# A change to a kernel

A Trainium2 kernel in raw Bass. Each change is traced through the code before it is run; then its result is given, and at the end why.

## The inputs

From the reference program:

~~~python
D_MODEL = 1024
BATCH = 1
SEQ = 256
DEPTH = 1
DEC_BATCH = 8
DEC_SEQ = 8
PAST_LEN = 2048
PAGE_SIZE = 128
SSD_INNER = 2 * D_MODEL
SSD_HEAD_DIM = 64
SSD_HEADS = SSD_INNER // SSD_HEAD_DIM
SSD_STATE = 128
SSD_GROUPS = 4
SSD_HPG = SSD_HEADS // SSD_GROUPS
CONV_K = 4
CONV_DIM = SSD_INNER + 2 * SSD_GROUPS * SSD_STATE
SSD_CHUNK = 128
GLA_HEADS = 4
GLA_KEY_DIM = D_MODEL // 2
GLA_VAL_DIM = D_MODEL
GLA_DK = GLA_KEY_DIM // GLA_HEADS
GLA_DV = GLA_VAL_DIM // GLA_HEADS
GLA_GATE_RANK = 16
GLA_TAU = 16.0
GLA_CHUNK = 64
N_EXPERTS = 16
N_EXPERT_GROUPS = 4
EXPERTS_PER_GROUP = N_EXPERTS // N_EXPERT_GROUPS
TOP_K = 2
EXPERT_FF = D_MODEL // 2
EPS = 1e-6
IN_SIZES = (SSD_INNER, CONV_DIM, SSD_HEADS, GLA_KEY_DIM, GLA_KEY_DIM, GLA_VAL_DIM, GLA_VAL_DIM,
            GLA_GATE_RANK, D_MODEL, D_MODEL)
IN_DIM = sum(IN_SIZES)
IN_OFFSETS = tuple(int(o) for o in np.cumsum(IN_SIZES)[:-1])
kernel_name = "hybrid_ssd_gla_moe_adaln_step"
~~~

The reference program's inputs, by name, type and shape:

~~~text
x_prompt: float32 [1, 256, 1024]
x_sample: float32 [8, 8, 1024]
c_prompt: float32 [1, 1024]
c_sample: float32 [8, 1024]
state_conv: float32 [1, 8, 3, 3072]
state_ssm: float32 [1, 8, 32, 64, 128]
state_gla: float32 [1, 8, 4, 128, 256]
w_ada: float32 [1, 1024, 6144]
b_ada: float32 [1, 6144]
norm1_w: float32 [1, 1024]
w_in: float32 [1, 1024, 10288]
conv_w: float32 [1, 4, 3072]
conv_b: float32 [1, 3072]
dt_bias: float32 [1, 32]
a_log: float32 [1, 32]
d_skip: float32 [1, 32]
ssd_norm_w: float32 [1, 2048]
w_ssd_br: float32 [1, 2048, 1024]
gla_gate_up: float32 [1, 16, 512]
gla_gate_b: float32 [1, 512]
gla_norm_w: float32 [1, 256]
w_gla_br: float32 [1, 1024, 1024]
merge_b: float32 [1, 2048]
w_out: float32 [1, 1024, 1024]
norm2_w: float32 [1, 1024]
w_router: float32 [1024, 16]
router_bias: float32 [16]
w_exp_gate: float32 [1, 16, 1024, 512]
w_exp_up: float32 [1, 16, 1024, 512]
w_exp_down: float32 [1, 16, 512, 1024]
final_norm_w: float32 [1024]
~~~

## The kernel

This version passes the check below. Parts that the changes do not touch are left out, as marked.

~~~python
from contextlib import ExitStack
import numpy as np
import concourse.bass as bass
from concourse import mybir
ALU = mybir.AluOpType
ACT = mybir.ActivationFunctionType
AX = mybir.AxisListType
F32 = mybir.dt.float32
U8 = mybir.dt.uint8
P = 128
D = 1024
KT = D // P
NP_, NS, ST = 256, 8, 8
NSAMP = NS * ST
T = NP_ + NSAMP
NSEQ = 1 + NS
HEADS, HD, NSTATE, GROUPS = 32, 64, 128, 4
PAIRS = HEADS // 2
PPG = PAIRS // GROUPS
GH, GDK, GDV = 4, 128, 256
RANK = 16
CONVK = 4
NX, NBC = 16, 8
NCONV = NX + NBC
E, EG, EPG, FF = 16, 4, 4, 512
# ... lines 26 to 36 left out
MASKED = LEVELS[2:]
# ... lines 38 to 43 left out
C_ID, C_U, C_R, C_ONE, C_CM, C_DM, C_RS, C_US, C_RSS, C_SEQ, C_PR = 0, 128, 256, 384, 512, 832, 1152, 1472, 1536, 1600, 1608
# ... lines 45 to 80 left out
def build(nc, d):
    ctx = ExitStack()
    with ctx:
        def sb(name, shape, dt=F32):
            return ctx.enter_context(nc.sbuf_tensor(name, shape, dt))
        def sem(name):
            return ctx.enter_context(nc.semaphore(name))
        ring = sb("ring", [P, R, CH])
        cst = sb("cst", [P, NC])
        lvw = sb("lvw", [P, len(MASKED) * T // 4], mybir.dt.int32)
        lvm = lvw[:, :].bitcast(U8).rearrange("p (l t) -> p l t", t=T)
# ... lines 92 to 108 left out
        cvs = sb("cvs", [P, NCONV, NS * 3])
        ncv = sb("ncv", [P, NCONV, NSEQ * 3])
        wdt = sb("wdt", [P, KT, HEADS])
        wgl = sb("wgl", [P, KT, RANK])
        gup = sb("gup", [RANK, 512])
        glr = sb("glr", [RANK, T])
        dtb = sb("dtb", [P, HEADS])
        aex = sb("aex", [P, HEADS])
# ... lines 117 to 120 left out
            def take(self, *dims, part=P):
                n = int(np.prod(dims))
                a = self.region[0:part, self.at:self.at + n]
                self.at += n
                assert self.at <= self.width, (self.at, self.width)
                if len(dims) == 2:
                    a = a.rearrange("p (a b) -> p a b", a=dims[0])
                if len(dims) == 3:
                    a = a.rearrange("p (a b c) -> p a b c", a=dims[0], b=dims[1])
                return a
# ... lines 131 to 148 left out
        gax = tmpx.take(GH, T)
        vst = tmpx.take(2, T)
# ... lines 151 to 161 stand in the diff
        pre = sb("pre", [P, 32 * 3 * 3 + 32 * 4 + 256 + 2 * T + 256])
        prc = Carve(pre, 32 * 9 + 128 + 256 + 2 * T + 256)
        dtx = prc.take(3, HEADS)
        dta = prc.take(3, HEADS)
        csT = prc.take(3, HEADS)
        wdec = prc.take(4, HEADS)
        EB = prc.take(NS, HEADS)
        dtm = prc.take(NS, HEADS)
        csF = prc.take(T)
# ... lines 171 to 205 left out
        wr = sb("wr", [P, KT, E])
        rb = sb("rb", [P, E])
# ... lines 208 to 228 left out
        ident = cst[:, C_ID:C_ID + P]
        upper = cst[:, C_U:C_U + P]
        after = cst[:, C_R:C_R + P]
# ... lines 232 to 242 left out
        TT = [(0, P, P), (P, 2 * P, P), (NP_, T, NSAMP)]
        s_first = sem("s_first")
        s_used = sem("s_used")
# ... lines 246 to 251 stand in the diff
        s_silc = sem("s_silc")
        s_nsq = sem("s_nsq")
# ... lines 254 to 276 left out
        s_kdm = sem("s_kdm")
        s_kdt = sem("s_kdt")
        s_kdc = sem("s_kdc")
        s_o = sem("s_o")
        s_oc = sem("s_oc")
        s_gs = sem("s_gs")
        s_gsa = sem("s_gsa")
        s_gpf = sem("s_gpf")
# ... lines 285 to 290 left out
        s_ncv = sem("s_ncv")
# ... lines 292 to 297 left out
        s_csa = sem("s_csa")
        s_btr = sem("s_btr")
        s_btc = sem("s_btc")
        s_cb = sem("s_cb")
# ... lines 302 to 308 stand in the diff
        s_L = sem("s_L")
        s_Lx = sem("s_Lx")
        s_M = sem("s_M")
        s_y = sem("s_y")
        s_yv = sem("s_yv")
# ... lines 314 to 322 left out
        s_set = sem("s_set")
# ... lines 324 to 417 left out
        def _(sp):
# ... lines 419 to 422 left out
            def gla_in(hd):
                if hd:
                    sp.wait_ge(s_o, hd)
                    sp.wait_ge(s_gsa, 8 * hd)
                sp.dma_start(sgi, d["sg"][hd]).then_inc(s_sgi, 16)
            def gla_out(hd, bp):
                sp.wait_ge(s_gsa, 8 * hd + 2 * bp + 2)
# ... lines 430 to 433 left out
            def ssd_in(q):
                if q >= 2:
                    sp.wait_ge(s_y, q - 1)
                    sp.wait_ge(s_sm, q - 1)
                else:
# ... lines 439 to 444 stand in the diff
                sp.wait_ge(s_pfc, q + 1)
                sp.dma_start(d["ssm_p"][q], fin2[:, q % 2]).then_inc(s_pf_out[q % 2], 16)
# ... lines 447 to 449 left out
            for s in range(N2 + LEAD):
# ... lines 451 to 455 left out
                for hd in range(GH):
# ... lines 457 to 461 left out
                    if x == F_SLOT[hd] + 4:
                        gla_out(hd, 3)
# ... lines 464 to 469 stand in the diff
            for q in range(PAIRS):
# ... lines 471 to 476 stand in the diff
            while nxt < C_GLA + R:
                load(nxt)
# ... lines 479 to 513 left out
            for t, (c0, c1, rows) in enumerate(TT):
                sp.wait_ge(s_f, t + 1)
                sp.dma_start(d["y"][c0:c1, :], hT[0:rows, t, :]).then_inc(s_out, 16)
            sp.wait_ge(s_out, 16 * 4)
            sp.wait_ge(s_pst, 16 * GH)
            for i in range(2):
                sp.wait_ge(s_sout[i], 16 * (PAIRS // 2))
                sp.wait_ge(s_pf_out[i], 16 * (PAIRS // 2))
                sp.wait_ge(s_sgo[i], 16 * 8)
        @block.tensor
        def _(pe):
# ... lines 525 to 543 left out
            def ada_turn(c, out):
                pe.wait_ge(s_adc, c + 1)
                for half in range(2):
                    mm = pe.transpose(out[:, half * NSEQ:(half + 1) * NSEQ], adaS[:, c % 2, half * P:half * P + P],
                                      ident[0:NSEQ, 0:NSEQ])
                mm.then_inc(s_adt, 1)
            def norm_sums(n, src):
                pe.wait_ge(s_nsq, n)
                for k in range(KT):
                    mm = pe.matmul(b[0][:, 0:T], ones, src[:, k, :], start=(k == 0), stop=(k == KT - 1))
# ... lines 554 to 558 left out
            for c in range(9):
# ... lines 560 to 564 left out
                    pe.wait_ge(s_ld0, 16 * 3)
                    ada_turn(c - 1, b[5][:, 2 * NSEQ * (c - 1):2 * NSEQ * c])
# ... lines 567 to 573 stand in the diff
            proj(0)
            pe.wait_ge(s_glrc, 1)
            for hd in range(GH):
                if hd >= 2:
                    pe.wait_ge(s_gxv, hd - 1)
                pe.matmul(b[2 + hd % 2][:, 0:T], gup[:, hd * P:hd * P + P], glr[:, :],
                          start=True, stop=True).then_inc(s_gate, 1)
            for g in range(1, 17):
# ... lines 582 to 584 left out
                if v >= 0:
# ... lines 586 to 588 left out
                    for t, (c0, c1, rows) in enumerate(TT):
                        mm = pe.transpose(b[4][0:rows, t * P:t * P + P], vst[:, v % 2, c0:c1], ident)
                    mm.then_inc(s_vtr, 1)
            def level(j):
# ... lines 593 to 606 left out
                for c0, c1, rows in TT[:3 if size <= ST else 2]:
                    mm = pe.matmul(bank[0:rows, c0:c1], left[:, c0:c1], right[:, c0:c1], start=True, stop=True)
                mm.then_inc(s_gp, 1)
            def kd_turn(hd):
                pe.wait_ge(s_kdm, 2 * hd + 1)
# ... lines 612 to 615 left out
                for t, (c0, c1, rows) in enumerate(TT):
                    mm = pe.transpose(b[4][0:rows, t * P:t * P + P], kd[:, c0:c1], ident)
                mm.then_inc(s_kdt, 1)
            def gla_o(hd):
                a = att[:, hd % 2, :]
                pe.wait_ge(s_gcp, NL * (hd + 1))
                pe.wait_ge(s_kdm, 2 * hd + 2)
# ... lines 623 to 627 left out
                for v in range(2):
# ... lines 629 to 633 left out
                    pe.matmul(o[:, NP_:T], vT[0:NSAMP, 2, cols], a[0:NSAMP, NP_:T], start=True, stop=True)
                    for s in range(NS):
                        mm = pe.matmul(o[:, NP_ + ST * s:NP_ + ST * s + ST], sgi[:, s, v * P:v * P + P],
# ... lines 637 to 639 left out
            def gla_state(hd, bp):
                pe.wait_ge(s_kdc, 2 * hd + 2)
                if bp:
                    pe.wait_ge(s_gsa, 8 * hd + 2 * bp)
# ... lines 644 to 646 left out
                mm.then_inc(s_gs, 1)
            def gla_prompt(hd):
                pe.wait_ge(s_gsa, 8 * hd + 8)
                for t in range(2):
                    mm = pe.matmul(b[4][:, 0:GDV], kdT[:, t, :], vT[:, t, hd * GDV:(hd + 1) * GDV],
# ... lines 652 to 657 stand in the diff
                        mm = pe.matmul(b[0][0:rows, t * HEADS:(t + 1) * HEADS], hF[:, k, c0:c1], wdt[:, k, :],
                                       start=(k == 0), stop=(k == KT - 1))
                mm.then_inc(s_dtp, 1)
            def sums():
# ... lines 662 to 673 left out
                pe.matmul(b[2][0:HEADS, 0:P], dta[:, 0, :], upper, start=True, stop=True)
                pe.matmul(b[2][0:HEADS, P:2 * P], dta[:, 1, :], upper, start=True, stop=True)
                pe.matmul(b[2][0:HEADS, NP_:T], dta[0:NSAMP, 2, :], upper_s, start=True, stop=True).then_inc(s_cs, 1)
            def b_turn(t):
                c0, c1, rows = TT[t]
# ... lines 679 to 683 left out
                for g in range(GROUPS):
                    mm = pe.transpose(b[0][0:rows, g * P:g * P + P], bcF[:, g, c0:c1], ident)
                mm.then_inc(s_btr, 1)
            def cb(g):
# ... lines 688 to 692 left out
                for c0, c1, rows in TT:
                    pe.matmul(b[3][0:rows, c0:c1], bcF[:, g, c0:c1], bcF[:, 4 + g, c0:c1], start=True, stop=True)
                pe.matmul(b[3][:, T:T + P], bcF[:, g, 0:P], bcF[:, 4 + g, P:2 * P],
                          start=True, stop=True).then_inc(s_cb, 1)
            for s in range(N2):
                if True:
# ... lines 699 to 731 left out
                    if s in (25, 26):
                        pe.wait_ge(s_osq, 1)
                        if s == 25:
                            pe.wait_ge(s_csa, 4)
# ... lines 736 to 745 left out
            for q in range(PAIRS):
# ... lines 747 to 751 left out
                for t, (c0, c1, rows) in enumerate(TT):
                    mm = pe.transpose(b[0][0:rows, t * P:t * P + P], xsF[:, q, c0:c1], ident)
                mm.then_inc(s_xt, 1)
# ... lines 755 to 767 stand in the diff
                x_, xd = xdt[:, q % 2], xdd[:, q % 2]
                pe.wait_ge(s_xdt, 2 * q + 2)
                if q:
                    pe.wait_ge(s_yv, 3 * q - 1)
                else:
                    pe.wait_ge(s_gpfc, GH)
                for j in range(2):
# ... lines 775 to 781 stand in the diff
                for s in range(NS):
# ... lines 783 to 789 stand in the diff
                pe.wait_ge(s_bm, g + 1)
                for half in range(2):
# ... lines 792 to 811 left out
            def y_sums():
                pe.wait_ge(s_sa, 2 * PAIRS)
                pe.wait_ge(s_pfc, PAIRS)
# ... lines 815 to 819 left out
            def tile(w, half, src, k0, first, last):
                for k in range(KT):
                    mm = pe.matmul(pj[half][:, 0:T], w[:, k, half * P:half * P + P], src[:, k0 + k, :],
# ... lines 823 to 885 left out
            for n in range(12):
# ... lines 887 to 889 left out
                for k in range(4):
                    f = 4 * (n % 2) + k
                    if n < 6:
                        c0, c1, rows = TT[n // 2]
# ... lines 894 to 938 left out
            with pe.Else():
# ... lines 940 to 976 left out
                for t, (c0, c1, rows) in enumerate(TT):
                    for half in range(2):
# ... lines 979 to 981 left out
                        for k in range(4):
                            mm = pe.transpose(b[n % 2][0:rows, k * P:k * P + P], yacc[:, 4 * half + k, c0:c1], ident)
# ... lines 984 to 992 left out
        def level_of(j):
            hd, lv = divmod(j, NL)
            size = LEVELS[lv]
            return hd, lv, size, NP_ if size > ST else T
        def seqs(a):
            return a[:, NP_:T].rearrange("p (s t) -> p s t", t=ST)
        @block.scalar
        def _(act):
# ... lines 1001 to 1011 stand in the diff
            def root(n):
                act.wait_ge(s_nss, n)
                act.activation(rst[:, :], b[0][:, 0:T], ACT.Sqrt, bias=eps, scale=1.0 / D).then_inc(s_nsd, 1)
            def shift(n, base):
                for k in range(KT):
                    act.wait_ge(s_hk, KT * (n - 1) + k + 1)
                    act.activation(hF[:, k, 0:NP_], hF[:, k, 0:NP_], ACT.Identity,
                                   bias=mod[:, base + k, 0:1]).then_inc(s_mp, 1)
            def ada_copy(c, src):
                act.wait_ge(s_used, c + 1 if c < 8 else C_P2 + 2 * (c - 8) + 2)
                if c >= 2:
                    act.wait_ge(s_adt, c - 1)
# ... lines 1024 to 1033 stand in the diff
            def evac(g):
                tile_done(act, g)
                src = pj[g % 2][:, 0:T]
                if g < 4:
                    act.activation(qF[:, g, :], src, ACT.Copy, scale=float(GDK) ** -0.5).then_inc(s_ev, 1)
                elif g < 8:
                    act.activation(kF[:, g - 4, :], src, ACT.Copy).then_inc(s_ev, 1)
                elif g < 16:
                    if g >= 10:
                        act.wait_ge(s_vtr, g - 9)
                    act.activation(vst[:, g % 2, :], src, ACT.Copy).then_inc(s_ev, 1)
                elif g < 24:
                    act.activation(rF[:, g - 16, :], src, ACT.Copy).then_inc(s_ev, 1)
                elif g < 48:
                    ct = g - 24
                    if ct >= 2:
                        act.wait_ge(s_cvd, 5 * (ct - 1))
                        act.wait_ge(s_ncv, 2 * (ct - 1))
                    row = ext[:, ct % 2, :]
                    act.activation(row[:, 3:S0], src[:, 0:NP_], ACT.Copy)
                    act.activation(row[:, S0:EXTW].rearrange("p (s t) -> p s t", t=SW)[:, :, 3:SW], seqs(src),
                                   ACT.Copy).then_inc(s_ev, 1)
                elif g < 64:
                    if g == 48:
                        act.wait_ge(s_kdm, 8)
                        act.wait_ge(s_o, GH)
                        act.wait_ge(s_gpf, GH)
                        act.wait_ge(s_oss, GH)
                    act.activation(zF[:, g - 48, :], src, ACT.Copy).then_inc(s_ev, 1)
                elif g < 72:
                    if g == 64:
                        act.wait_ge(s_onv, 14)
                    act.activation(rF[:, g - 64, :], src, ACT.Copy).then_inc(s_ev, 1)
                else:
                    t = g - 72
                    act.activation(gbF[:, t, :], src, ACT.Sigmoid,
# ... lines 1070 to 1074 left out
            act.activation(gax, gax, ACT.Exp, scale=-1.0).then_inc(s_gxa, 1)
# ... lines 1076 to 1079 left out
            for s in range(N2):
                for j in (2 * s, 2 * s + 1):
                    if j < NL * GH and j % NL:
                        hd, lv, size, n = level_of(j)
                        act.wait_ge(s_ge, 8 * hd + lv)
                        act.activation(ebuf[:, j % 2, 0:n], ebuf[:, j % 2, 0:n], ACT.Exp,
                                       scale=1.0 / TAU).then_inc(s_gexp, 1)
                if s in F_SLOT:
                    hd = F_SLOT.index(s)
                    act.wait_ge(s_kde, hd + 1)
                    act.activation(ekd, ekd, ACT.Exp, scale=1.0 / TAU).then_inc(s_kdx, 1)
                    if hd:
                        act.wait_ge(s_kdm, 2 * hd)
                        act.wait_ge(s_gsa, 8 * hd)
                    act.activation(eg, gF[:, hd, NP_:T], ACT.Exp, scale=1.0 / TAU).then_inc(s_kdx, 1)
# ... lines 1095 to 1097 left out
                for hd in range(GH):
# ... lines 1099 to 1102 left out
                    if s == F_SLOT[hd] + 4:
                        act.wait_ge(s_gpf, hd + 1)
# ... lines 1105 to 1112 left out
                if s == 21:
# ... lines 1114 to 1116 left out
                    act.activation(dta, dta, ACT.Exp, scale=-1.0).then_inc(s_dta, 1)
                    act.wait_ge(s_dta, 3)
                    act.activation(dta, dta, ACT.Ln, bias=1.0).then_inc(s_dta, 1)
                if s == 23:
# ... lines 1121 to 1123 left out
                    act.activation(wdec[:, 0:3, :], b[1][:, 96:192].rearrange("p (a b) -> p a b", a=3),
                                   ACT.Exp).then_inc(s_csa, 1)
                    act.activation(wdec[0:NSAMP, 3, :], b[1][0:NSAMP, 192:224], ACT.Exp).then_inc(s_csa, 1)
# ... lines 1127 to 1132 stand in the diff
                    act.wait_ge(s_btr, t + 1)
                    act.activation(bT[0:rows, t, :], b[0][0:rows, :], ACT.Copy).then_inc(s_btc, 1)
                if s == 28:
                    act.wait_ge(s_onv, 4)
# ... lines 1137 to 1153 stand in the diff
                act.wait_ge(s_pf, q + 1)
                if q >= 2:
# ... lines 1156 to 1161 left out
            act.wait_ge(s_y, PAIRS)
            act.wait_ge(s_sm, PAIRS)
            for i in range(2):
                act.wait_ge(s_sout[i], 16 * (PAIRS // 2))
# ... lines 1166 to 1176 left out
                act.wait_ge(s_mxv, 24 + 3 * t + 3)
                act.activation(hF[:, t, :], x2[:, t, :], ACT.Square).then_inc(s_sq, 1)
# ... lines 1179 to 1185 stand in the diff
            for n in range(6):
                t, half = divmod(n, 2)
# ... lines 1188 to 1191 left out
            for n in range(12):
# ... lines 1193 to 1195 left out
                dst = xT[:, t] if n < 6 else wT if n < 8 else gT[:, t - 4]
                act.activation(dst[0:rows, half * 512:half * 512 + 512], (b[4], b[5], pj[0], pj[1])[n % 4][0:rows, :],
                               ACT.Copy).then_inc(s_tmc, 1)
            with act.If(few(act)):
# ... lines 1200 to 1218 left out
                for t, (c0, c1, rows) in enumerate(TT):
# ... lines 1220 to 1246 left out
            for t, (c0, c1, rows) in enumerate(TT):
# ... lines 1248 to 1252 left out
                               scale=1.0 / D).then_inc(s_fsd, 1)
        @block.gpsimd
# ... lines 1255 to 1261 stand in the diff
                    if j < NL * GH and j % NL:
                        hd, lv, size, n = level_of(j)
# ... lines 1264 to 1273 left out
                if s in F_SLOT:
# ... lines 1275 to 1279 left out
                    pool.tensor_tensor(kd, kF[:, hd, :], ekd, ALU.mult).then_inc(s_kdm, 1)
                    pool.wait_ge(s_kdx, 2 * hd + 2)
                    pool.tensor_tensor(qg, qF[:, hd, NP_:T], eg, ALU.mult).then_inc(s_kdm, 1)
                ct = s - 8
                if 0 <= ct < NCONV:
# ... lines 1285 to 1288 left out
                    pool.tensor_copy(row[:, :, 0:3], cvs[:, c, :].rearrange("p (s t) -> p s t", t=3)).then_inc(s_pre_x, 1)
                ct = s - 9
                if 0 <= ct < NCONV:
# ... lines 1292 to 1294 left out
                    pool.tensor_copy(ncv[:, c, 0:3], row[:, S0 - 3:S0]).then_inc(s_ncv, 1)
                    pool.tensor_copy(ncv[:, c, 3:27].rearrange("p (s t) -> p s t", t=3),
                                     row[:, S0:EXTW].rearrange("p (s t) -> p s t", t=SW)[:, :, SW - 3:SW]).then_inc(s_ncv, 1)
                if s == 22:
                    pool.wait_ge(s_dtv, 4)
                    pool.tensor_tensor(dtm[0:NSAMP], dta[0:NSAMP, 2:3, :].to_broadcast([NSAMP, NS, HEADS]),
                                       seqm.unsqueeze(2).to_broadcast([NSAMP, NS, HEADS]), ALU.mult).then_inc(s_dtm, 1)
            for q in range(PAIRS):
                g = q // PPG
                if q % PPG == 0:
                    if q:
                        pool.wait_ge(s_sn, 2 * q)
                    else:
                        pool.wait_ge(s_btc, 3)
                        pool.wait_ge(s_gs, 4 * GH)
# ... lines 1310 to 1313 left out
                        pool.wait_ge(s_cvd, 5 * NCONV)
                        pool.wait_ge(s_kdc, 2 * GH)
                        pool.wait_ge(s_gsa, 8 * GH)
                        pool.wait_ge(s_csa, 4)
                    pool.tensor_tensor(bm[0:NSAMP], bT[0:NSAMP, 2:3, g * P:g * P + P].to_broadcast([NSAMP, NS, P]),
                                       seqm.unsqueeze(2).to_broadcast([NSAMP, NS, P]), ALU.mult).then_inc(s_bm, 1)
# ... lines 1320 to 1327 left out
                pool.tensor_tensor(byhead(o_[:, 0:2]), byhead(x_[:, 0:2]),
                                   wdec[:, 0:2, hs].unsqueeze(3).to_broadcast([P, 2, 2, HD]), ALU.mult).then_inc(s_xdd, 1)
                pool.tensor_tensor(byhead(o_[:, 2:3]), byhead(x_[:, 0:1]),
                                   wdec[:, 2:3, hs].unsqueeze(3).to_broadcast([P, 1, 2, HD]), ALU.mult).then_inc(s_xdd, 1)
# ... lines 1332 to 1337 left out
                pool.tensor_tensor(byhead(so[:, q % 2]), byhead(sn[:, q % 2]),
                                   EB[:, :, hs].unsqueeze(3).to_broadcast([P, NS, 2, HD]), ALU.mult).then_inc(s_sm, 1)
# ... lines 1340 to 1363 left out
        def masked_cb(dve, g):
# ... lines 1365 to 1369 left out
            dve.tensor_tensor(o_[:, 0:NP_], b[3][:, 0:NP_], cmask[:, 0:NP_], ALU.mult).then_inc(s_cbc, 1)
            dve.tensor_tensor(o_[0:NSAMP, NP_:T], b[3][0:NSAMP, NP_:T], cmask[0:NSAMP, NP_:T], ALU.mult).then_inc(s_cbc, 1)
            dve.tensor_copy(o_[:, T:T + P], b[3][:, T:T + P]).then_inc(s_cbc, 1)
        @block.vector
        def _(dve):
            nv = Chain(dve, s_nv)
            st = Chain(dve, s_set)
# ... lines 1377 to 1379 left out
            def norm(n, src=None):
                if src is not None:
                    dve.tensor_tensor(hF[:, :, :], src, src, ALU.mult).then_inc(s_nsq, 1)
# ... lines 1383 to 1385 left out
            def scales(base, w):
                nv(dve.scalar_tensor_tensor(modA[:, :, :], mod[:, base:base + 8, :], 1.0,
                                            vec[:, w:w + 8].unsqueeze(2).to_broadcast([P, KT, NSEQ]), ALU.add, ALU.mult))
                nv.wait()
            def modulate(src, shift):
                for k in range(KT):
                    dve.scalar_tensor_tensor(hF[:, k, 0:NP_], src[:, k, 0:NP_], modA[:, k, 0:1], rst[:, 0:NP_],
                                             ALU.mult, ALU.mult).then_inc(s_hk, 1)
                hs = hF[:, :, NP_:T].rearrange("p k (s t) -> p k s t", t=ST)
                nv(dve.tensor_tensor(hF[:, :, NP_:T], src[:, :, NP_:T],
                                     rst[:, NP_:T].unsqueeze(1).to_broadcast([P, KT, NSAMP]), ALU.mult))
                nv.wait()
                nv(dve.tensor_tensor(hs, hs, modA[:, :, 1:].unsqueeze(3).to_broadcast([P, KT, NS, ST]), ALU.mult))
                nv.wait()
                dve.tensor_tensor(hs, hs, mod[:, shift:shift + 8, 1:].unsqueeze(3).to_broadcast([P, KT, NS, ST]),
# ... lines 1401 to 1404 left out
            dve.tensor_tensor(mod[:, 0:16, :], b[5][:, 0:16 * NSEQ].rearrange("p (a b) -> p a b", b=NSEQ),
                              vec[:, 0:16].unsqueeze(2).to_broadcast([P, 16, NSEQ]), ALU.add).then_inc(s_mod, 1)
# ... lines 1407 to 1419 left out
            for v in range(8):
                dve.wait_ge(s_vtr, v + 1)
                dve.tensor_copy(vT[:, 0:2, v * P:v * P + P],
# ... lines 1423 to 1428 stand in the diff
                    return
                if j >= 2 and 8 * hd + lv > 2:
# ... lines 1431 to 1433 left out
                mid = v[:, :, size // 2 - 1:size // 2].to_broadcast([P, n // size, size // 2])
                dve.tensor_tensor(eu, up, mid, ALU.subtract)
                dve.tensor_tensor(el, mid, lo, ALU.subtract).then_inc(s_ge, 1)
            def merge(j):
# ... lines 1438 to 1441 left out
                if lv == 0:
                    if hd >= 2:
                        dve.wait_ge(s_o, hd - 1)
                    dve.tensor_tensor(a[:, 0:NP_], bank[:, 0:NP_], dmask[:, 0:NP_], ALU.mult)
                    dve.tensor_tensor(a[0:NSAMP, NP_:T], bank[0:NSAMP, NP_:T], dmask[0:NSAMP, NP_:T],
# ... lines 1447 to 1452 left out
                m = lvm[:, MASKED.index(size), :]
                ins = dve.copy_predicated(a[:, 0:NP_], m[:, 0:NP_], bank[:, 0:NP_])
                if size <= ST:
                    ins = dve.copy_predicated(a[0:NSAMP, NP_:T], m[0:NSAMP, NP_:T], bank[0:NSAMP, NP_:T])
                ins.then_inc(s_gcp, 1)
            def new_states(hd, bp):
                dve.wait_ge(s_gs, 4 * hd + bp + 1)
# ... lines 1460 to 1464 left out
                for j in range(2):
                    s = 2 * bp + j
                    dve.scalar_tensor_tensor(sgo[:, bp % 2, j, :], sgi[:, s, :], eg[:, ST * s + ST - 1:ST * s + ST],
                                             b[4][:, j * GDV:(j + 1) * GDV], ALU.mult, ALU.add).then_inc(s_gsa, 1)
            def conv(ct):
                c = chan(ct)
                row = ext[:, ct % 2, :]
                dst = bcF[:, ct, :] if ct < 8 else xsF[:, ct - 8, :]
# ... lines 1473 to 1477 left out
                if ct == 0:
                    st.wait()
# ... lines 1480 to 1492 left out
            for s in range(N2 + 1):
# ... lines 1494 to 1505 left out
                if s in F_SLOT:
                    hd = F_SLOT.index(s)
                    g_ = gF[:, hd, :]
                    if hd:
                        dve.wait_ge(s_kdm, 2 * hd)
                    dve.tensor_scalar(ekd[:, 0:NP_], g_[:, 0:NP_], g_[:, NP_ - 1:NP_], -1.0, ALU.subtract, ALU.mult)
                    dve.tensor_tensor(seqs(ekd), seqs(g_)[:, :, ST - 1:ST].to_broadcast([P, NS, ST]), seqs(g_),
                                      ALU.subtract).then_inc(s_kde, 1)
                for hd in range(GH):
                    if s == F_SLOT[hd] + 1:
                        dve.wait_ge(s_kdt, hd + 1)
                        if hd:
                            dve.wait_ge(s_gs, 4 * hd)
                            dve.wait_ge(s_gpf, hd)
                        dve.tensor_copy(kdT, b[4][:, 0:2 * P].rearrange("p (a b) -> p a b", a=2)).then_inc(s_kdc, 1)
                        dve.tensor_tensor(kdm[0:NSAMP], b[4][0:NSAMP, 2 * P:3 * P].unsqueeze(1).to_broadcast([NSAMP, NS, P]),
                                          seqm.unsqueeze(2).to_broadcast([NSAMP, NS, P]), ALU.mult).then_inc(s_kdc, 1)
                    if s == F_SLOT[hd] + 2:
                        new_states(hd, 0)
                if 0 <= s - 9 < NCONV:
                    conv(s - 9)
                if s == 21:
                    dve.wait_ge(s_dtp, 1)
                    dve.tensor_tensor(dtx[:, 0:2, :], b[0][:, 0:64].rearrange("p (a b) -> p a b", a=2),
                                      dtb[:, :].unsqueeze(1).to_broadcast([P, 2, HEADS]), ALU.add).then_inc(s_dtv, 1)
                    dve.tensor_tensor(dtx[0:NSAMP, 2, :], b[0][0:NSAMP, 64:96], dtb[0:NSAMP, :], ALU.add).then_inc(s_dtv, 1)
                if s == 22:
# ... lines 1533 to 1536 left out
                    dve.scalar_tensor_tensor(dta, dtx, -1.0, aex[:, :].unsqueeze(1).to_broadcast([P, 3, HEADS]),
                                             ALU.mult, ALU.mult).then_inc(s_dtv, 1)
                if s == 23:
                    dve.wait_ge(s_cs, 1)
                    dve.tensor_copy(csT[:, 0:2, :], b[1][:, 0:64].rearrange("p (a b) -> p a b", a=2)).then_inc(s_dtv, 1)
                    dve.tensor_copy(csT[0:NSAMP, 2, :], b[1][0:NSAMP, 64:96]).then_inc(s_dtv, 1)
                if s == 24:
                    dve.wait_ge(s_oc, 2 * GH)
                    dve.wait_ge(s_kdm, 2 * GH)
# ... lines 1546 to 1553 stand in the diff
                        dve.wait_ge(s_oss, hd + 1)
                        if hd == 0:
                            dve.wait_ge(s_kdx, 2 * GH)
# ... lines 1557 to 1573 left out
                if s and s % 2 == 0:
                    c = 7 + s // 2
                    dve.wait_ge(s_adt, c + 1)
                    dve.tensor_tensor(mod[:, 2 * c:2 * c + 2, :], b[5][:, 256:256 + 2 * NSEQ].rearrange("p (a b) -> p a b", b=NSEQ),
                                      vec[:, 2 * c:2 * c + 2].unsqueeze(2).to_broadcast([P, 2, NSEQ]),
                                      ALU.add).then_inc(s_mod, 1)
            for q in range(PAIRS):
# ... lines 1581 to 1584 left out
                if q >= 2:
                    dve.wait_ge(s_y, q - 1)
                    dve.wait_ge(s_xdd, 3 * (q - 1))
                elif q == 0:
                    dve.wait_ge(s_ncv, 2 * NCONV)
                    dve.wait_ge(s_pst, 16 * GH)
                dve.tensor_tensor(x_[:, 0:2].rearrange("p a (h c) -> p a h c", h=2),
                                  b[0][:, 0:2 * P].rearrange("p (a h c) -> p a h c", a=2, h=2),
                                  dtx[:, 0:2, hs].unsqueeze(3).to_broadcast([P, 2, 2, HD]), ALU.mult).then_inc(s_xdt, 1)
                dve.tensor_tensor(x_[0:NSAMP, 2].rearrange("p (h c) -> p h c", h=2),
                                  b[0][0:NSAMP, 2 * P:3 * P].rearrange("p (h c) -> p h c", h=2),
# ... lines 1596 to 1612 stand in the diff
                if q:
# ... lines 1614 to 1620 stand in the diff
                for half in range(2):
                    dve.wait_ge(s_sn, 2 * q + half + 1)
# ... lines 1623 to 1627 left out
            dve.wait_ge(s_yv, 3 * PAIRS)
# ... lines 1629 to 1634 left out
            for i in range(2):
                dve.wait_ge(s_sout[i], 16 * (PAIRS // 2))
# ... lines 1637 to 1665 left out
            dve.tensor_copy(gsx.rearrange("p k (s t) -> p k s t", t=ST),
                            mod[:, 40:48, 1:].unsqueeze(3).to_broadcast([P, KT, NS, ST])).then_inc(s_gsx, 1)
# ... lines 1668 to 1696 left out
            st.wait()
# ... lines 1698 to 1835 left out
def kernel(**inputs):
# ... lines 1837 to 1844 left out
    ssd = [cols(a["w_ssd_br"][0][h * D:(h + 1) * D]) for h in range(2)]
    w = np.empty((N_CHUNK, P, CH), np.float32)
    for n, c in enumerate(ORDER):
# ... lines 1848 to 1853 left out
        elif c[0] == "ssd":
            w[n] = ssd[c[2]][c[1]]
# ... lines 1856 to 1867 left out
    ds = np.repeat(a["d_skip"][0].reshape(PAIRS, 2), HD, axis=1)
# ... lines 1869 to 1872 left out
    cst, lvm = constants()
    arrays = {
        "w": w, "x": fmajor(x), "c": fmajor(c), "vec": vec, "cst": cst, "lvm": lvm,
        "cvs": fmajor(a["state_conv"][0].reshape(NS * 3, -1)),
        "wdt": w_in[:, W_DT:W_DT + HEADS].reshape(KT, P, HEADS).transpose(1, 0, 2),
        "wgl": w_in[:, W_GLR:W_GLR + RANK].reshape(KT, P, RANK).transpose(1, 0, 2),
        "gup": a["gla_gate_up"][0],
        "dt_bias": a["dt_bias"][0], "a_log": a["a_log"][0], "router_bias": a["router_bias"],
        "wr": a["w_router"].reshape(KT, P, E).transpose(1, 0, 2),
        "sg": a["state_gla"][0].transpose(1, 2, 0, 3),
        "ss": a["state_ssm"][0].reshape(NS, PAIRS, P, NSTATE).transpose(1, 3, 0, 2),
    }
    outs = {
        "y": (T, D), "conv_new": (P, NCONV, NSEQ * 3), "ssm_p": (PAIRS, NSTATE, P), "gla_p": (GH, GDK, GDV),
        "ss_new": (PAIRS, NSTATE, NS, P), "sg_new": (GH, GDK, NS, GDV),
# ... lines 1888 to 1890 left out
    d = {k[3:]: nc.dram_tensor(k, v.shape, mybir.dt.from_np(v.dtype), kind="ExternalInput").ap() for k, v in arrays.items()}
    for k, shape in outs.items():
# ... lines 1893 to 1898 stand in the diff
    y = o["y"]
    cv = o["conv_new"].transpose(2, 1, 0).reshape(NSEQ, 3, NCONV * P)
    sp = o["ssm_p"].transpose(0, 2, 1).reshape(1, 1, HEADS, HD, NSTATE)
    ss = o["ss_new"].transpose(2, 0, 3, 1).reshape(1, NS, HEADS, HD, NSTATE)
    sg = o["sg_new"].transpose(2, 0, 1, 3)[None]
    outs_ = (y[None, :NP_], y[NP_:].reshape(NS, ST, D), cv[None, :1], sp, o["gla_p"][None, None], cv[None, 1:], ss, sg)
    return tuple(np.ascontiguousarray(v) for v in outs_)
~~~

## The check

Each version is built for the chip and then run in the instruction-level simulator with its race detector on. The run must end, and the outputs must be finite and agree with the reference within bounds. A version can fail by a data race, a semaphore race, a deadlock, NaN or inf, wrong values, a read of memory that it has not written, or a refusal by the build. The simulator fills memory that was never written with NaN and refuses most reads of bytes that still belong to an earlier tile.

## Change 1, to the kernel above

~~~diff
--- before.py
+++ after.py
@@ -151,11 +151,10 @@
         ssd = Carve(G, 9900)
         sn = ssd.take(2, NS, P)
         so = ssd.take(2, NS, P)
-        L = ssd.take(2, T)
-        M = ssd.take(2, T)
+        L = ssd.take(4, T).rearrange("p (b a) t -> p b a t", b=2)
         cbm = ssd.take(2, 448)
         bm = ssd.take(NS, P)
-        eb = ssd.take(192)
+        eb = ssd.take(2, 192)
         t2 = ssd.take(192)
         xdt = ssd.take(2, 3, P)
         xdd = ssd.take(2, 4, P)
@@ -246,6 +245,7 @@
         s_ready = [sem(f"s_ready{i}") for i in range(R)]
         s_ld0 = sem("s_ld0")
         s_ld1 = sem("s_ld1")
+        s_ld2 = sem("s_ld2")
         s_ldc = sem("s_ldc")
         s_adc = sem("s_adc")
         s_adt = sem("s_adt")
@@ -302,7 +302,8 @@
         s_cbc = sem("s_cbc")
         s_bm = sem("s_bm")
         s_xt = sem("s_xt")
-        s_csb = sem("s_csb")
+        s_csd = sem("s_csd")
+        s_csb = [sem("s_csb0"), sem("s_csb1")]
         s_ebc = sem("s_ebc")
         s_xdt = sem("s_xdt")
         s_xdd = sem("s_xdd")
@@ -439,6 +440,19 @@
                     sp.wait_ge(s_onv, 14)
                     sp.wait_ge(s_gp, NL * GH)
                 sp.dma_start(sn[:, q % 2], d["ss"][q]).then_inc(s_sin[q % 2], 16)
+            def sums_in(q):
+                if q >= 2:
+                    sp.wait_ge(s_y, q - 1)
+                else:
+                    sp.wait_ge(s_csd, 16)
+                    sp.wait_ge(s_gs, 4 * GH)
+                    sp.wait_ge(s_gsa, 8 * GH)
+                    sp.wait_ge(s_gpf, GH)
+                    sp.wait_ge(s_kdm, 2 * GH)
+                    sp.wait_ge(s_kdc, 2 * GH)
+                sp.dma_start(L[:, q % 2].rearrange("p a t -> p (a t)"),
+                             d["csd"][2 * q:2 * q + 2].rearrange("a t -> (a t)").partition_broadcast(P)
+                             ).then_inc(s_csb[q % 2], 16)
             def ssd_out(q):
                 sp.wait_ge(s_sa, 2 * q + 2)
                 sp.dma_start(d["ss_new"][q], so[:, q % 2]).then_inc(s_sout[q % 2], 16)
@@ -464,6 +478,8 @@
                         if hd + 1 < GH:
                             gla_in(hd + 1)
                         gla_fin(hd)
+            sums_in(0)
+            sums_in(1)
             ssd_in(0)
             ssd_in(1)
             nxt = C_P3 + LEAD
@@ -471,6 +487,8 @@
                 while nxt <= C_P3 + 3 * q // 4 + R - 1 and nxt < C_MOE:
                     load(nxt)
                     nxt += 1
+                if q + 2 < PAIRS:
+                    sums_in(q + 2)
                 ssd_out(q)
                 if q + 2 < PAIRS:
                     ssd_in(q + 2)
@@ -567,7 +585,7 @@
                 if c == 5:
                     norm_sums(1, hF)
             h_ready(1)
-            pe.wait_ge(s_ld1, 16 * 9)
+            pe.wait_ge(s_ld1, 16 * 2)
             for k in range(KT):
                 mm = pe.matmul(b[1][0:RANK, 0:T], wgl[:, k, :], hF[:, k, :], start=(k == 0), stop=(k == KT - 1))
             mm.then_inc(s_glr, 1)
@@ -652,6 +670,7 @@
                                    start=(t == 0), stop=(t == 1))
                 mm.then_inc(s_gpf, 1)
             def dt_proj():
+                pe.wait_ge(s_ld2, 16 * 7)
                 pe.wait_ge(s_gcp, NL * GH)
                 for t, (c0, c1, rows) in enumerate(TT):
                     for k in range(KT):
@@ -755,13 +774,7 @@
                 pe.wait_ge(s_csa, 4)
                 pe.wait_ge(s_onv, 4)
                 if q:
-                    pe.wait_ge(s_L, 6 * q)
-                    pe.wait_ge(s_ebc, 2 * q)
                     pe.wait_ge(s_pfc, q)
-                for j in range(2):
-                    h = 2 * q + j
-                    pe.matmul(b[1 + j][:, 0:T], ident[0:HEADS, h:h + 1].to_broadcast([HEADS, P]), csF[0:HEADS, :],
-                              start=True, stop=True).then_inc(s_csb, 1)
                 before, afterwards = p3_tiles(q)
                 for t in before:
                     proj(48 + t)
@@ -775,7 +788,7 @@
                     pe.wait_ge(s_M, 2 * q + j + 1)
                     for t, (c0, c1, rows) in enumerate(TT):
                         pe.matmul(b[4][64 * j:64 * j + 64, c0:c1], x_[0:rows, t, 64 * j:64 * j + 64],
-                                  M[0:rows, j, c0:c1], start=True, stop=True)
+                                  L[0:rows, q % 2, j, c0:c1], start=True, stop=True)
                 pe.wait_ge(s_xdd, 3 * q + 3)
                 pe.matmul(b[4][:, T:T + P], xd[:, 0, :], cbm[:, g % 2, T:T + P], start=True, stop=True)
                 pe.wait_ge(s_sin[q % 2], 16 * (q // 2 + 1))
@@ -783,7 +796,6 @@
                     mm = pe.matmul(b[4][:, T + P + ST * s:T + P + ST * s + ST], sn[:, q % 2, s, :],
                                    bcF[:, 4 + g, NP_ + ST * s:NP_ + ST * s + ST], start=True, stop=True)
                 mm.then_inc(s_y, 1)
-                pe.wait_ge(s_ebc, 2 * q + 2)
                 pe.matmul(b[2][:, T:T + P], bT[:, 0, g * P:g * P + P], xd[:, 2, :], start=True, stop=False)
                 pe.matmul(b[2][:, T:T + P], bT[:, 1, g * P:g * P + P], xd[:, 1, :],
                           start=False, stop=True).then_inc(s_pf, 1)
@@ -1001,11 +1013,7 @@
             act.dma_start(scF[:, :, :], d["c"]).then_inc(s_ldc, 16)
             for dst, src in ((oF[:, :, :], "x"), (cst[:, :], "cst"), (vec[:, :], "vec")):
                 act.dma_start(dst, d[src]).then_inc(s_ld0, 16)
-            for dst, src in ((wgl[:, :, :], d["wgl"]), (gup[:, :], d["gup"]), (lvw[:, :], d["lvm"]),
-                             (cvs[:, :, :], d["cvs"]), (wdt[:, :, :], d["wdt"]),
-                             (dtb[:, :], d["dt_bias"].partition_broadcast(P)),
-                             (aex[:, :], d["a_log"].partition_broadcast(P)), (wr[:, :, :], d["wr"]),
-                             (rb[:, :], d["router_bias"].partition_broadcast(P))):
+            for dst, src in ((wgl[:, :, :], d["wgl"]), (gup[:, :], d["gup"])):
                 act.dma_start(dst, src).then_inc(s_ld1, 16)
             act.wait_ge(s_ldc, 16)
             act.activation(scF[:, :, :], scF[:, :, :], ACT.Silu).then_inc(s_silc, 1)
@@ -1024,10 +1032,16 @@
                 act.activation(adaS[:, c % 2, :], src[0:NSEQ, 0:256], ACT.Copy).then_inc(s_adc, 1)
             for c in range(8):
                 ada_copy(c, b[2 + c % 2])
+                if c == 3:
+                    for dst, src in ((lvw[:, :], d["lvm"]), (cvs[:, :, :], d["cvs"]), (wdt[:, :, :], d["wdt"]),
+                                     (dtb[:, :], d["dt_bias"].partition_broadcast(P)),
+                                     (aex[:, :], d["a_log"].partition_broadcast(P)), (wr[:, :, :], d["wr"]),
+                                     (rb[:, :], d["router_bias"].partition_broadcast(P))):
+                        act.dma_start(dst, src).then_inc(s_ld2, 16)
                 if c == 6:
                     root(1)
             shift(1, 0)
-            act.wait_ge(s_ld1, 16 * 9)
+            act.wait_ge(s_ld2, 16 * 7)
             act.activation(aex[:, :], aex[:, :], ACT.Exp).then_inc(s_dta, 1)
             act.wait_ge(s_glr, 1)
             act.activation(glr[:, :], b[1][0:RANK, 0:T], ACT.Copy).then_inc(s_glrc, 1)
@@ -1127,6 +1141,8 @@
                     act.activation(EB, b[1][:, 224:480].rearrange("p (a b) -> p a b", a=NS),
                                    ACT.Exp).then_inc(s_csa, 1)
                     act.activation(csF[0:HEADS, :], b[2][0:HEADS, 0:T], ACT.Copy).then_inc(s_csa, 1)
+                    act.wait_ge(s_csa, 4)
+                    act.dma_start(d["csd"], csF[0:HEADS, :]).then_inc(s_csd, 16)
                 if 25 <= s < 28:
                     t = s - 25
                     rows = TT[t][2]
@@ -1137,17 +1153,21 @@
                     act.activation(rsg, rsg, ACT.Sqrt).then_inc(s_osd, 1)
             act.wait_ge(s_cvd, 5 * NCONV)
             act.activation(xsF[:, 12:16, :], xsF[:, 12:16, :], ACT.Silu).then_inc(s_slu, 1)
+            def sum_exp(q):
+                act.wait_ge(s_csb[q % 2], 16 * (q // 2 + 1))
+                if q >= 2:
+                    act.wait_ge(s_yv, 3 * q - 4)
+                for j in range(2):
+                    act.activation(eb[64 * j:64 * j + 64, q % 2, :], L[64 * j:64 * j + 64, q % 2, j, P:T],
+                                   ACT.Exp).then_inc(s_ebc, 1)
+            act.wait_ge(s_ncv, 2 * NCONV)
+            sum_exp(0)
             for q in range(PAIRS):
-                if q:
-                    act.wait_ge(s_yv, 3 * q - 1)
-                else:
-                    act.wait_ge(s_ncv, 2 * NCONV)
-                if q:
-                    act.wait_ge(s_y, q)
                 for j in range(2):
                     act.wait_ge(s_L, 3 * (2 * q + j + 1))
-                    act.activation(M[:, j, :], L[:, j, :], ACT.Exp).then_inc(s_Lx, 1)
-                    act.activation(eb[64 * j:64 * j + 64, :], b[1 + j][64 * j:64 * j + 64, P:T], ACT.Exp).then_inc(s_ebc, 1)
+                    act.activation(L[:, q % 2, j, :], L[:, q % 2, j, :], ACT.Exp).then_inc(s_Lx, 1)
+                if q + 1 < PAIRS:
+                    sum_exp(q + 1)
                 before, afterwards = p3_tiles(q)
                 for t in before:
                     evac(48 + t)
@@ -1179,7 +1199,7 @@
             root(2)
             shift(2, 24)
             act.wait_ge(s_rtp, 1)
-            act.wait_ge(s_set, 5)
+            act.wait_ge(s_set, 4)
             act.activation(scr[:, 0:2, :], b[1][:, 0:2 * E].rearrange("p (a b) -> p a b", a=2),
                            ACT.Sigmoid).then_inc(s_rta, 1)
             act.activation(scr[0:NSAMP, 2, :], b[1][0:NSAMP, 2 * E:3 * E], ACT.Sigmoid).then_inc(s_rta, 1)
@@ -1255,7 +1275,7 @@
         def _(pool):
             pool.dma_start(d["xd"][XROWS:XROWS + CAP, :], d["w"][0][0:CAP // 2].rearrange("p (a c) -> (p a) c", a=2)
                            ).then_inc(s_pad, 16)
-            pool.wait_ge(s_ld1, 16 * 9)
+            pool.wait_ge(s_ld2, 16 * 7)
             pool.wait_ge(s_ld0, 16 * 3)
             for s in range(N2 + 1):
                 for j in (2 * s, 2 * s + 1):
@@ -1423,6 +1443,7 @@
                                 b[4][:, 0:2 * P].rearrange("p (a b) -> p a b", a=2)).then_inc(s_vcp, 1)
                 dve.tensor_copy(vT[0:NSAMP, 2, v * P:v * P + P], b[4][0:NSAMP, 2 * P:3 * P]).then_inc(s_vcp, 1)
             dve.wait_ge(s_gxv, 9)
+            dve.wait_ge(s_ld2, 16 * 7)
             def exponents(j):
                 hd, lv, size, n = level_of(j)
                 if not lv:
@@ -1546,8 +1567,6 @@
                     dve.tensor_tensor(osq, oF[:, :, :], oF[:, :, :], ALU.mult).then_inc(s_osq, 1)
                     dve.wait_ge(s_gpf, GH)
                     dve.wait_ge(s_gs, 4 * GH)
-                    for i in range(2):
-                        st(dve.memset(L[64:P, i, NP_:T], 0.0)) if i == 0 else dve.memset(L[64:P, i, NP_:T], 0.0)
                 if s in (26, 27):
                     for j in range(2):
                         hd = 2 * (s - 26) + j
@@ -1596,17 +1615,16 @@
                                   dtx[0:NSAMP, 2, hs].unsqueeze(2).to_broadcast([NSAMP, 2, HD]), ALU.mult).then_inc(s_xdt, 1)
                 for j in range(2):
                     h = 2 * q + j
-                    dve.wait_ge(s_csb, h + 1)
-                    if q:
-                        dve.wait_ge(s_Lx, h - 1)
+                    dve.wait_ge(s_csb[q % 2], 16 * (q // 2 + 1))
+                    dve.wait_ge(s_ebc, 2 * q + 2)
                     for t, (c0, c1, rows) in enumerate(TT):
-                        dve.tensor_scalar(L[0:rows, j, c0:c1], b[1 + j][0:rows, c0:c1], csT[0:rows, t, h:h + 1], 0.0,
+                        dve.tensor_scalar(L[0:rows, q % 2, j, c0:c1], L[0:rows, q % 2, j, c0:c1], csT[0:rows, t, h:h + 1], 0.0,
                                           ALU.subtract, ALU.min).then_inc(s_L, 1)
                 for j in range(2):
                     h = 2 * q + j
                     dve.wait_ge(s_Lx, h + 1)
                     dve.wait_ge(s_cbc, 3 * g + 3)
-                    dve.tensor_tensor(M[:, j, :], M[:, j, :], cbm[:, g % 2, 0:T], ALU.mult).then_inc(s_M, 1)
+                    dve.tensor_tensor(L[:, q % 2, j, :], L[:, q % 2, j, :], cbm[:, g % 2, 0:T], ALU.mult).then_inc(s_M, 1)
                 yv = Chain(dve, s_yv, 3 * q)
                 dve.wait_ge(s_y, q + 1)
                 dve.wait_ge(s_ebc, 2 * q + 2)
@@ -1614,7 +1632,7 @@
                     yv.wait()
                 yv(dve.scalar_tensor_tensor(xsF[:, q, :], xsF[:, q, :], vec[:, V_DS + q:V_DS + q + 1], b[4][:, 0:T],
                                             ALU.mult, ALU.add))
-                yv(dve.tensor_tensor(t2, b[4][:, T:512], eb, ALU.mult))
+                yv(dve.tensor_tensor(t2, b[4][:, T:512], eb[:, q % 2, :], ALU.mult))
                 yv.wait()
                 yv(dve.tensor_tensor(xsF[:, q, P:T], xsF[:, q, P:T], t2, ALU.add))
                 dve.wait_ge(s_sm, q + 1)
@@ -1893,6 +1911,7 @@
         d[k] = nc.dram_tensor(f"out_{k}", shape, F32, kind="ExternalOutput").ap()
     d["xd"] = nc.dram_tensor("xd", (XROWS + CAP, D), F32, kind="Internal").ap()
     d["yd"] = nc.dram_tensor("yd", (E, CAP, D), F32, kind="Internal").ap()
+    d["csd"] = nc.dram_tensor("csd", (HEADS, T), F32, kind="Internal").ap()
     build(nc, d)
     r = _run(nc, [arrays], core_ids=[0]).results[0]
     o = {k: np.asarray(r[f"out_{k}"]) for k in outs}
~~~

### Trace

1. Hunks in order.
- Carve of `G`: `L` becomes four rows viewed as slot × head, `M` goes, `eb` doubles.
- Semaphores: `s_ld2` and `s_csd` are new, and `s_csb` becomes a pair.
- SP: `sums_in(q)` broadcasts two rows of `d["csd"]` into `L[:, q % 2]`. It is called for 0 and 1, then for q+2.
- PE: the `s_ld1` count drops to 2, `dt_proj` waits `s_ld2`, the broadcast matmuls into b[1], b[2] go with three waits, y reads `L`, and the `s_ebc` wait before `s_pf` goes.
- ACT: the loads split in two, `csF` is stored to DRAM, `sum_exp` is new, exp runs in place, and the `s_set` count goes 5 to 4.
- Pool and DVE: `s_ld2` waits. DVE: the `L` memset goes, subtract and multiply run in place, `eb` is indexed by slot.
- Host side: internal DRAM `csd` of (32, 320).

2. Space. `sn` 2048, `so` 2048, `L` 1280, `cbm` 896, `bm` 1024, `eb` 384, `t2` 192, `xdt` 768, `xdd` 1024 sum to 9664 floats, and the assertion allows 9900. `cbm` and `bm` keep their offsets. The `L` slots occupy 4096..4736 and 4736..5376, which are exactly the old `L` and `M`. `xdt` and `xdd` move up by 192.

3. Load split. `s_ld1` now gets 2 × 16 = 32, and PE waits `16 * 2` before `wgl`; `gup` follows on the same queue. `s_ld2` gets seven DMAs, 112. `wdt` is read in `dt_proj` after `pe.wait_ge(s_ld2, 16 * 7)`, and the router's `wr` comes later on PE. `cvs` is read by Pool after its wait. `aex` is rewritten by ACT after `act.wait_ge(s_ld2, 16 * 7)`. DVE waits before `exponents`, hence before `lvm`, `dtb` and `rb`. ACT issues the seven inside `ada_copy` at c = 3, before its own wait, so no cycle forms. No printed line still waits for 144 on `s_ld1`.

4. Is `csF` complete when it is stored? `s_csa` receives two increments for `wdec`, one for `EB` and one for `csF`. `act.wait_ge(s_csa, 4)` stands directly before the DMA, so the activation has written. SP waits `s_csd` 16 before its first read of `csd`, and the Trainium skill's DMA page says the full 16 means that all data landed. Later reads come after on SP's own stream, so the DRAM read-after-write is ordered.

5. Shapes. `d["csd"][2q:2q+2]` flattens to 640 values, broadcast to [128, 640]. The destination is `L[:, q % 2]` flattened to [128, 640], contiguous per partition. Only the source repeats, which the DMA page allows.

6. First trip, q = 0.
- SP fills slot 0, `s_csb[0]` = 16.
- ACT `sum_exp(0)` reads `L[0:64, 0, 0, 128:320]` and `L[64:128, 0, 1, 128:320]`, writes `eb` slot 0, `s_ebc` = 2.
- DVE waits `s_csb[0]` ≥ 16 and `s_ebc` ≥ 2, then subtracts in place. Raw sums are therefore consumed before they are overwritten. `s_L` reaches 3, then 6.
- ACT exponentiates after 3 and 6, `s_Lx` = 1, 2. DVE multiplies, `s_M` = 1, 2. PE waits `s_M` and reads.
- ACT then does `sum_exp(1)` on `s_csb[1]` ≥ 16, whose DMA was issued by the second initial call.

7. Middle trip, q = 2. `sums_in(2)` waits `s_y` ≥ 1; that increment follows PE's reads of slot 0 for pair 0, and PE's matmuls complete in order by the skill's TensorE page. `s_csb[0]` goes to 32, which `sum_exp(2)` and DVE both await as 16 * 2. For `eb` slot 0, `s_yv` ≥ 3·2 − 4 = 2 is the second DVE increment of pair 0, the `t2` product that read it. Last trip: q = 15 waits `s_csb[1]` ≥ 128, the eighth DMA on it, and `s_yv` ≥ 41 = 3·13 + 2. The counts agree.

8. Could two DMAs share one count in flight? The next one on a given `s_csb` waits for `s_y` of two pairs earlier, which lies behind ACT's and DVE's passing of the previous value. No such overlap exists.

9. Cycle check. In SP trip q, `sums_in(q + 2)` waits `s_y` ≥ q+1, and `ssd_out(q)` follows. PE's pair q uses slot data requested two trips before and `sn` from `ssd_in(q)`, also requested earlier. Weight loads precede the call in that trip. ACT's `sum_exp(q + 1)` stands before the `evac` of pair q; it needs the DMA gated by `s_y` ≥ q and `s_yv` ≥ 3q − 1 of pair q−1, both behind work that ACT finished in trip q−1. PE's pair q waiting on evacuation does not feed back. The chain advances.

10. Removed memset. Rows 64 to 127 of columns 256 to 319 are now filled by the DMA on all 128 partitions. They skip the subtract, so exp sees raw cumulative sums. Those come from `dta` scaled by −1 and a positive `aex`, so they are nonpositive and exp is at most 1. PE uses only `L[0:rows, ...]`, 64 rows there, so the values do not matter. The `st` chain loses exactly one counted step, and `s_set` 5 becomes 4 to match.

11. Removed PE waits. `s_L` and `s_ebc` guarded b[1] and b[2] against the broadcast matmuls. With those gone, b[2] columns 320 to 447 are still guarded by `s_pfc` ≥ q, and the csF read of b[2] by `s_csa` ≥ 4. b[4] keeps `s_yv` ≥ 3q − 1. No collision appears.

12. DVE's `csT` was written by DVE itself at s = 23. ACT waits `s_cvd` 120, incremented by later DVE ops, before `sum_exp(0)`, and DVE waits on the resulting `s_ebc`. The read-after-write on one engine is thereby covered.

13. First overwrite of old `G` contents. The initial DMAs wait `s_gs`, `s_gsa`, `s_gpf`, `s_kdm` and `s_kdc` at full counts, closing the GLA consumers on PE, DVE and Pool. They wait on neither `s_ncv`, `s_cvd` nor `s_pst`, and old `M` was first written after `s_ncv`. Does `ext` or a GLA output buffer lie at 4736..5376? The carve lines are left out. The `s_ncv` wait still precedes the `eb` write, and DVE's waits still precede `xdt`. No printed line puts such a buffer under `L`. Likewise `eb` slot 0 is now written without DVE's `s_pst` wait behind it, and no printed line ties the two.

14. Operands: ACT at start partition 64 with 64 rows on both sides, and DVE fp32 in place over identical ranges. Both are legal.

15. Weighing: every printed handoff closes. The riskiest new access is the initial `sums_in` write over the old GLA region, closed as far as printed by `sp.wait_ge(s_gsa, 8 * GH)` and its neighbours; the unseen carve leaves a data race as the remaining doubt. The forecast is that this version should pass.

Verdict before the run: it passes the check (chance of passing: 72 in 100).

### Result

The version passed the check.

## Why change 1 passed

A near version deadlocked:

~~~text
DeadlockException: Deadlock detected!
simulate(): machine quiescent with 52 timeline(s) still parked — deadlock:
  core 0 I-3485: parked on SemWait { wait: SyncWait { sync_type: semaphore, id: 218, ant_name: Some("s_htc"), wait_mode: sem_ge_imm, wait_value: Some(1), wait_reg: None }, receive_overhead_ns: 29 }
  core 0 I-426: parked on SemWait { wait: SyncWait { sync_type: semaphore, id: 222, ant_name: Some("s_xd"), wait_mode: sem_ge_imm, wait_value: Some(96), wait_reg: None }, receive_overhead_ns: 0 }
[cut]
~~~

From that version to this one:

~~~diff
--- before.py
+++ after.py
@@ -1200,5 +1200,5 @@
             shift(2, 24)
             act.wait_ge(s_rtp, 1)
-            act.wait_ge(s_set, 5)
+            act.wait_ge(s_set, 4)
             act.activation(scr[:, 0:2, :], b[1][:, 0:2 * E].rearrange("p (a b) -> p a b", a=2),
                            ACT.Sigmoid).then_inc(s_rta, 1)
~~~

The easiest place to break was a bare count. The change deletes `st(dve.memset(L[64:P, i, NP_:T], 0.0)) if i == 0 else dve.memset(L[64:P, i, NP_:T], 0.0)`. Of its two memsets only the one with i = 0 went through `st`, the chain on `s_set`, so DVE now gives `s_set` one increment fewer. Elsewhere ACT waited for the literal total, `act.wait_ge(s_set, 5)`, before the router sigmoids; the version that passes has `act.wait_ge(s_set, 4)`.

The rule comes from the code: a wait for a literal total can be met only if that many increments remain. The near version differs in that line alone. It kept 5 and went quiescent with 52 timelines parked. The printed message names waits on `s_htc` ≥ 1 and `s_xd` ≥ 96 and is cut, so ACT's wait is not among those shown. Likely ACT stopped at `s_set` and the others are downstream of it.

The memset itself is not missed: the broadcast from `csd` writes all 128 partitions of `L`, and PE reads `L[0:rows, q % 2, j, c0:c1]`. Slot reuse holds by `sp.wait_ge(s_y, q - 1)`. A run on a chip: not run.

The trace in hindsight. Step 10 decided it: the chain loses one counted step and 5 becomes 4. The near version confirms that.

Step 1 is false in "go with three waits": that hunk removes two, `pe.wait_ge(s_L, 6 * q)` and `pe.wait_ge(s_ebc, 2 * q)`; the third is the one before `s_pf`, which the step lists again. Step 3 is false in "inside `ada_copy` at c = 3": the DMAs stand in the loop after that call returns. Neither alters a conclusion.

Step 13 rested on the left-out carve; the pass settles, for the simulator, its doubt about older buffers under `L` and `eb`. Step 12 rested on `s_cvd` increments in left-out lines, and step 10's absolute total on unseen `st` calls.

To carry over. When a change deletes an instruction that incremented a semaphore through a chain, count how many increments go and check each literal wait on that semaphore on other engines, even far from the edit.
